# A change to a kernel

A Trainium2 kernel in raw Bass. Each change is traced through the code before it is run; then its result is given, and at the end why.

## The inputs

From the reference program:

~~~python
D_MODEL = 1024
BATCH = 1
SEQ = 256
DEPTH = 1
D_A = D_MODEL
K_A = 3
D_B = D_MODEL
K_B = 31
N_MEM = 256
N_HEADS = 4
HEAD_DIM = D_MODEL // N_HEADS
D_ATT = N_HEADS * HEAD_DIM
N_BRANCH = 3
D_FF = 2816
K_F = 3
EPS = 1e-6
IN_SPLITS = (3 * D_A, 3 * D_A + 2 * D_B, 3 * D_A + 2 * D_B + D_ATT)
D_IN = 3 * D_A + 2 * D_B + D_ATT + N_BRANCH * D_MODEL
DEPTH_2 = 2
GRID_W = 64
HEAD_DIM_2 = 64
Q_BLOCK = 128
ROPE_THETA = 10000.0
A_HEADS = 8
A_KV_HEADS = 2
B_HEADS = 8
B_Q_RANK = 384
B_KV_RANK = 256
B_NOPE = 64
B_ROPE = 32
B_V = 64
C_HEADS = 16
C_WIN_ROWS = 8
C_WIN_COLS = 16
D_FF_2 = 4 * D_MODEL
A_Q = A_HEADS * HEAD_DIM_2
A_KV = A_KV_HEADS * HEAD_DIM_2
EVEN_SPLITS = (A_Q, A_Q + A_KV, A_Q + 2 * A_KV, A_Q + 2 * A_KV + B_Q_RANK,
               A_Q + 2 * A_KV + B_Q_RANK + B_KV_RANK)
EVEN_IN = A_Q + 2 * A_KV + B_Q_RANK + B_KV_RANK + B_ROPE
MIX_WIDTH = A_HEADS * HEAD_DIM_2 + B_HEADS * B_V
C_WIDTH = C_HEADS * HEAD_DIM_2
N_EVEN = (DEPTH_2 + 1) // 2
def setup_inputs(seed=0):
    out = dict(first_inputs(seed))
    for name, value in second_inputs(seed + 1).items():
        if name != "x":
            out[name + "_2"] = value
    return out
def setup_inputs(seed=0):
    import zlib
    import numpy as np
    out = dict(_drawn_inputs(seed))
    spreads = {}
    factors = {'norm_mem_g': 8.0,
     'b_gate': 8.0,
     'conv_b_bias': 3.004,
     'ln_b_g': 6.469,
     'ln_b_b': 6.22,
     'norm_ffn_g': 3.825,
     'norm_mix_2': 3.0,
     'ev_a_q_norm_2': 8.0,
     'ev_a_k_norm_2': 8.0,
     'ev_b_q_norm_2': 8.0,
     'ev_b_kv_norm_2': 8.0,
     'od_rpb_2': 5.035}
    for name, (base, spread) in spreads.items():
        noise = np.random.default_rng([zlib.crc32(name.encode()), seed]).standard_normal(out[name].shape)
        drawn = base * np.exp(spread * noise) if base else spread * noise
        out[name] = __import__('jax').numpy.asarray(drawn.astype(out[name].dtype))
    for name, factor in factors.items():
        out[name] = (out[name] * factor).astype(out[name].dtype)
    return out
~~~

## The kernel

This version passes the check below. Parts that the changes do not touch are left out, as marked.

~~~python
from contextlib import ExitStack
import concourse.bass as bass
from concourse import mybir
F32 = mybir.dt.float32
F32R = mybir.dt.float32r
ACT = mybir.ActivationFunctionType
ALU = mybir.AluOpType
AX = mybir.AxisListType
P = 128
S = 256
T = S // P
D = 1024
KD = D // P
EPS = 1e-6
R = 3
# ... lines 16 to 21 stand in the diff
D_FF2 = 4096
FP = D_FF2 // 256
MEM_HEADS, MEM_HD = 4, 256
A_HEADS, A_KV, B_HEADS, HD = 8, 2, 8, 64
B_NOPE, B_ROPE = 64, 32
B_QK = B_NOPE + B_ROPE
B_Q_RANK, B_KV_RANK = 384, 256
EV_IN = 1440
Z_K, Z_V, Z_CQ, Z_CKV, Z_KR = 512, 640, 768, 1152, 1408
C_HEADS = 16
GRID_W = 64
RPB_H, RPB_W = 15, 31
NEG = -1.0e30
V_CONVB, V_CONVA, V_MIX, V_MEM, V_GATE, V_CBIAS, V_LNG, V_LNB, V_FFN = 0, 31, 34, 35, 36, 39, 40, 41, 42
V_MIX2, V_FFN2, V_LAT, NV = 43, 45, 47, 48
G_UGQ, G_KV, G_CVB, G_GATE, G_AO, G_ATT, G_BO, G_WO = 0, 12, 20, 32, 44, 48, 52, 56
G_FFN1 = 60
G_EV = G_FFN1 + 3 * FG
G_UQ, G_UKV, G_EVO = G_EV + 8, G_EV + 11, G_EV + 12
G_F2A = G_EVO + 4
G_QK = G_F2A + 2 * FP
G_V, G_ODO = G_QK + 8, G_QK + 12
G_F2B = G_ODO + 4
G_END = G_F2B + 2 * FP
LOW4 = {0: 1, 1: 1, 2: 1, 3: 1}
HIGH4 = {4: 1, 5: 1, 6: 1, 7: 1}
HEADS16 = {2: 8, 3: 8, **HIGH4}
PHASES = [
    ("setup", {0: 1}), ("n_mix", LOW4), ("ugq", {1: 4, 2: 4}), ("setup2", {3: 1}), ("n_mem", LOW4),
    ("kv", {**LOW4, **HIGH4}), ("cvb", {0: 4, 1: 4, 2: 4}), ("gate", {0: 4, 1: 4, 2: 4}),
# ... lines 52 to 60 stand in the diff
    count, uses = [0] * 8, {}
    for name, used in PHASES:
        uses[name] = list(count)
        for bank, n in used.items():
            count[bank] += n
    return uses
USES = earlier_bank_uses()
NORMS = ["n_mix", "n_mem", "n_ffn", "fin1", "n_mix2a", "n_ffn2a", "n_mix2b", "n_ffn2b", "fin2"]
TNORMS = ["n_mix", "n_mem", "n_ffn", "n_mix2a", "n_ffn2a", "n_mix2b", "n_ffn2b"]
TGAIN = [V_MIX, V_MEM, V_FFN, V_MIX2, V_FFN2, V_MIX2 + 1, V_FFN2 + 1]
def two_blocks(nc, d, out):
    with ExitStack() as ctx:
        def sb(name, shape, dt=F32):
            return ctx.enter_context(nc.sbuf_tensor(name, shape, dt))
        def sem(name):
            return ctx.enter_context(nc.semaphore(name))
# ... lines 77 to 79 left out
        p_hi = sb("p_hi", [P, KD * S], F32R)
        p_lo = sb("p_lo", [P, KD * S], F32R)
# ... lines 82 to 84 left out
        xn = sb("xn", [P, T, D])
# ... lines 86 to 90 left out
        UP = K_B - 1 + S
        misc = sb("misc", [P, KD * UP + KD * S])
# ... lines 93 to 98 left out
        ps = ctx.enter_context(nc.psum_tensor("ps", [P, 8, BW], F32))
# ... lines 100 to 108 left out
        def gain(row, c):
            return vec[:, c * NV + row:c * NV + row + 1]
        def bank(b, a=0, z=BW):
            return ps[:, b, a:z]
# ... lines 113 to 116 left out
        conv = misc[:, KD * UP:KD * UP + KD * S]
# ... lines 118 to 134 left out
        unit_hi, unit_lo = (q_hi, p_hi), (q_lo, p_lo)
        PT = slice(UNIT, UNIT + T * S)
        bsc = misc[:, 0:1024].rearrange("p (b t n) -> p b t n", b=2, t=T)
        raw_in = [sem(f"raw_in{r}") for r in range(R)]
        hi_ready = sem("hi_ready")
        lo_ready = sem("lo_ready")
        slot_used = sem("slot_used")
        bank_read = [sem(f"bank_read{b}") for b in range(8)]
        mem_in, x_in, vec_in, cwf_in = sem("mem_in"), [sem(f"x_in{t}") for t in range(T)], sem("vec_in"), sem("cwf_in")
        gain_in, rope_in, rpb_in = sem("gain_in"), sem("rope_in"), sem("rpb_in")
        const_ready = sem("const_ready")
# ... lines 146 to 152 stand in the diff
                                                 sem("ln_hi"), sem("ln_lo"))
        mg, mg_hi, mg_lo = sem("mg"), sem("mg_hi"), sem("mg_lo")
        at_s, at_max, at_nm, at_e = sem("at_s"), sem("at_max"), sem("at_nm"), sem("at_e")
        at_rs, at_p, at_t, at_h, at_v = sem("at_rs"), sem("at_p"), sem("at_t"), sem("at_h"), sem("at_v")
        qk_hi, qk_lo, v_hi, v_lo, v_zero = sem("qk_hi"), sem("qk_lo"), sem("v_hi"), sem("v_lo"), sem("v_zero")
        o_hi = sem("o_hi")
        f_y, f_c, f_s, f_u, f_hi, f_lo = sem("f_y"), sem("f_c"), sem("f_s"), sem("f_u"), sem("f_hi"), sem("f_lo")
        f2_r, f2_sq, f2_hi, f2_lo = sem("f2_r"), sem("f2_sq"), sem("f2_hi"), sem("f2_lo")
        fin_x, rows_done = sem("fin_x"), sem("rows_done")
        norm_sum, ln_dg, ln_bc = sem("norm_sum"), sem("ln_dg"), sem("ln_bc")
        h_sq, h_ss, h_ms, h_r, h_n = sem("h_sq"), sem("h_ss"), sem("h_ms"), sem("h_r"), sem("h_n")
        l_sq, l_ms, l_r, l_x, l_tr, l_hi = sem("l_sq"), sem("l_ms"), sem("l_r"), sem("l_x"), sem("l_tr"), sem("l_hi")
        rope_a, rope_b, ev_tr, bias_step = sem("rope_a"), sem("rope_b"), sem("ev_tr"), sem("bias_step")
        out_done = sem("out_done")
# ... lines 167 to 172 left out
        def heads_even():
# ... lines 174 to 177 left out
            rows = (slice(0, B_QK),) * 2
# ... lines 179 to 195 left out
        def unit_parts(u, unit, H):
            hi_part, lo_part = unit_sides(u, H)
            qk = []
# ... lines 199 to 206 left out
        def _(sp):
# ... lines 208 to 210 left out
            def load(g, src, kk, i=0):
# ... lines 212 to 214 left out
                sp.dma_start(raw[:, g % R, 0:kk * n].rearrange("p (k n) -> p k n", k=kk),
                             src).then_inc(raw_in[g % R], 16)
            def cols(w, c0):
                return d[w].rearrange("(k p) n -> p k n", p=P)[:, :, bass.ds(c0, 256)]
            def rows(w, k0, kk):
# ... lines 220 to 278 left out
        def _(pool):
# ... lines 280 to 287 left out
            nc.gpsimd.memset(uglu[:, :, 0:K_B - 1], 0.0).then_inc(glu, 1)
# ... lines 289 to 296 left out
            def lower(places):
                for src, up, low in places:
                    last = nc.gpsimd.tensor_tensor(out=low, in0=src, in1=up.bitcast(F32), op=ALU.subtract)
                return last
            def attention(name):
                units, H, u0, n0, scale, biased, k = ATT[name]
                if H == 1:
                    for part, u in (("qk", 0), ("v", 0), ("qk", 1), ("qk", 2), ("v", 1), ("qk", 3), ("v", 2), ("v", 3)):
                        pool.wait_ge(qk_hi if part == "qk" else v_hi, u + 1)
                        qk, v = unit_parts(u, units[u], H)
                        if part == "qk":
                            lower(qk).then_inc(qk_lo, 1)
                        else:
                            lower([v]).then_inc(v_lo, 1)
                        if part == "qk" and u == 3:
# ... lines 312 to 315 left out
                for i in range(-H - 1, H * len(units) + 2):
# ... lines 317 to 320 left out
                    if i >= 2 and (i - 2) % H == 0 and (i - 2) // H < len(units):
                        u = (i - 2) // H
                        pool.wait_ge(v_hi, u0 + u + 1)
# ... lines 324 to 329 stand in the diff
            pool.dma_start(gfin, d["norm_final_g"].partition_broadcast(P)).then_inc(gain_in, 16)
            pool.dma_start(gq, d["gq"].partition_broadcast(P)).then_inc(rope_in, 16)
            pool.dma_start(gk, d["gk"].partition_broadcast(P)).then_inc(rope_in, 16)
# ... lines 333 to 339 left out
            attention("att2")
# ... lines 341 to 343 left out
            for half in range(2):
                src = bass.AP(d["rpb_rev"].tensor, (5 - half) * RPB_W + 15 - 63,
                              [[1, GRID_W], [RPB_H * RPB_W, C_HEADS], [1, 219]])
                pool.dma_start(rpb[64 * half:64 * half + 64], src).then_inc(rpb_in, 16)
            pool.wait_ge(rpb_in, 32)
            steps = 0
            for h in range(C_HEADS):
# ... lines 351 to 353 left out
                for c0, base, sign in ((0, 8, 1), (16, 7 - 16, -1)):
                    for half in range(2):
                        part = bias[64 * half:64 * half + 64, h, :, c0:c0 + 48]
                        pool.wait_ge(bias_step, steps)
# ... lines 358 to 361 left out
                pool.wait_ge(bias_step, steps)
# ... lines 363 to 367 left out
        def _(act):
            def hi(g, i=0):
                if isinstance(i, int):
                    g, i = g + R * i, 0
                    if g >= G_END:
                        return
                act.wait_ge(raw_in[g % R], 16 * (g // R + 1) + 16 * i)
                if g >= R:
                    act.wait_ge(slot_used, g - R + 1 + R * i)
                nc.scalar.activation(whi[:, g % R, :], raw[:, g % R, :], ACT.Copy).then_inc(hi_ready, 1)
            def squares(name, src, ready=None):
                n = NORMS.index(name)
                for b in range(2 * T):
                    if ready:
                        ready(b)
                    t, m = b // 2, b % 2
                    half = slice(BW * m, BW * m + BW)
                    last = nc.scalar.activation(xn[:, t, half], src[:, t, half], ACT.Square,
                                                accum_out=ss[:, T * n + t, m:m + 1])
                    if m:
                        last.then_inc(norm_sq, 1)
            def norm_upper(name, dst):
                m = TNORMS.index(name)
                for c in range(KD):
                    act.wait_ge(norm_tr, 4 * m + c // 2 + 1)
                    nc.scalar.activation(dst[:, c * S:(c + 1) * S], bank(c // 2, c % 2 * S, c % 2 * S + S), ACT.Copy,
                                         scale=gain(TGAIN[m], c)).then_inc(norm_hi, 1)
# ... lines 395 to 413 left out
            def attention(name, late=None):
                units, H, u0, n0, scale, biased, k = ATT[name]
                N = H * len(units)
                for i in range(N + 3):
# ... lines 418 to 420 left out
                    if i < N:
# ... lines 422 to 424 left out
                        for t in range(T):
                            src = bsc[:, i % 2, t, :] if biased else bank(i % 2, t * S, t * S + S)
# ... lines 427 to 443 left out
                for b in range(4):
                    nc.scalar.activation(p_hi[:, BW * b:BW * (b + 1)], bank(4 + b), ACT.Copy).then_inc(o_hi, 1)
            act.dma_start(vec_rows, d["vecs"]).then_inc(vec_in, 16)
            act.dma_start(mem_rows, d["mem"].rearrange("(t p) n -> p t n", p=P)).then_inc(mem_in, 16)
# ... lines 448 to 456 stand in the diff
            U = USES["ugq"]
            with act.Fori(0, 4) as i:
                hi(G_UGQ + 3, i)
                act.wait_ge(slot_used, G_UGQ + 2 + 3 * i)
                act.wait_ge(glu, i + 1)
# ... lines 462 to 489 left out
            with act.Fori(0, 4) as i:
                for j in range(3):
                    act.wait_ge(slot_used, G_GATE + j + 1 + 3 * i)
# ... lines 493 to 508 left out
            nc.scalar.activation(ln_sqs, conv, ACT.Square).then_inc(ln_sq, 1)
            attention("att1")
            act.wait_ge(ln_z, 1)
            for c in range(KD):
                nc.scalar.activation(conv[:, c * S:(c + 1) * S], conv[:, c * S:(c + 1) * S], ACT.Silu,
                                     scale=gain(V_LNG, c), bias=gain(V_LNB, c)).then_inc(ln_y, 1)
                if c % 4 == 3:
                    act.wait_ge(ln_y, c + 1)
                    nc.scalar.activation(q_hi[:, 1024 * (c // 4):1024 * (c // 4) + 1024],
                                         conv[:, 1024 * (c // 4):1024 * (c // 4) + 1024], ACT.Copy).then_inc(ln_hi, 1)
# ... lines 519 to 521 left out
            for i in range(4):
                act.wait_ge(mg, 4 + i + 1)
                nc.scalar.activation(p_hi[:, BW * i:BW * (i + 1)], merged[:, BW * i:BW * (i + 1)],
                                     ACT.Copy).then_inc(mg_hi, 1)
# ... lines 526 to 533 stand in the diff
            hi(G_WO + 6)
            def last_tap(i, part, b, n):
                act.wait_ge(slot_used, n)
                if part and not isinstance(i, int):
                    act.wait_ge(f_u, i)
                for h in range(2):
                    dst = work[:, BW * part + S * h:BW * part + S * h + S]
                    c = 2 * FT + part * (FT // 2) + 2 * i + h
                    last = nc.scalar.activation(dst, bank(b, S * h, S * h + S), ACT.Copy, scale=cwf[:, bass.ds(c, 1)])
# ... lines 543 to 565 left out
            squares("n_mix2a", x, lambda b: act.wait_ge(fin_x, b // 2 + 1))
# ... lines 567 to 592 left out
            for c in range(5):
                nc.scalar.activation(p_hi[:, c * S:(c + 1) * S], bank(c // 2, c % 2 * S, c % 2 * S + S), ACT.Copy,
                                     scale=gain(V_LAT, c)).then_inc(l_hi, 1)
# ... lines 596 to 607 left out
            for i in range(11):
                act.wait_ge(ev_tr, i + 1)
                n, b = BW, i % 4
                if i < 2:
                    dst = qT_a[:, BW * i:BW * i + BW]
                elif i == 2:
                    dst, n = kT_a, S
                else:
                    reg = kreg if i < 7 else vreg
                    dst = reg[0:B_QK, BW * ((i - 3) % 4):BW * ((i - 3) % 4) + BW]
                src = ps[0:B_QK, b, :] if i > 2 else bank(b, 0, n)
                nc.scalar.activation(dst, src, ACT.Copy).then_inc(bank_read[b], 1)
                if i == 2:
                    zeros_beside_values((q_hi, q_lo, p_hi, p_lo))
                    for b in range(3):
                        act.wait_ge(bank_read[b], USES["ev_tr"][b] + 1)
                    queries_keys("att2", 0)
                    queries_keys("att2", 1)
# ... lines 626 to 632 stand in the diff
                if FP * k + n > 0:
                    act.wait_ge(f2_sq, FP * k + n + 3 * i)
                nc.scalar.activation(work[:, 0:BW], bank(slot), ACT.Relu).then_inc(f2_r, 1)
                hi(up + 3, 2 * i)
                act.wait_ge(f2_sq, FP * k + n + 1 + 3 * i)
                nc.scalar.activation(q_hi[:, BW * slot:BW * slot + BW], work[:, 1024:1536], ACT.Copy).then_inc(f2_hi, 1)
            def ffn2(k, g0):
# ... lines 640 to 644 left out
                with act.Fori(0, (FP - 1) // 3 - 1) as i:
# ... lines 646 to 658 left out
            for b in range(4):
                act.wait_ge(bank_read[b], USES["qk"][b] + 2)
            queries_keys("att3", 0)
            for i in range(3):
                hi(G_V + i + 3)
            def after_values():
                act.wait_ge(slot_used, G_V + 4)
                queries_keys("att3", 1)
# ... lines 667 to 669 left out
                zeros_beside_values((p_hi, p_lo))
                for b in range(4, 8):
                    act.wait_ge(bank_read[b], USES["v"][b] + 1)
            attention("att3", after_values)
# ... lines 674 to 680 stand in the diff
        @block.vector
        def _(dve):
            def lo(g, i=0):
                if isinstance(i, int):
                    g, i = g + R * i, 0
                    if g >= G_END:
                        return
                dve.wait_ge(hi_ready, g + 1 + R * i)
                nc.vector.tensor_tensor(wlo[:, g % R, :], raw[:, g % R, :], whi[:, g % R, :].bitcast(F32),
                                        ALU.subtract).then_inc(lo_ready, 1)
            def mean_square(n, t):
                c = T * n + t
                dve.wait_ge(norm_sq, c + 1)
                nc.vector.tensor_tensor(sm[:, c:c + 1], ss[:, c, 0:1], ss[:, c, 1:2], ALU.add).then_inc(norm_sum, 1)
                dve.wait_ge(norm_sum, c + 1)
                nc.vector.tensor_scalar(ms[:, c:c + 1], sm[:, c:c + 1], 1.0 / D, EPS, ALU.mult,
                                        ALU.add).then_inc(norm_ms, 1)
            def normalise(name, src, with_stats=True):
# ... lines 699 to 702 left out
                for t in range(T):
                    dve.wait_ge(norm_r, T * n + t + 1)
                    nc.vector.tensor_scalar(xn[:, t, :], src[:, t, :], rr[:, T * n + t:T * n + t + 1], None,
                                            ALU.mult).then_inc(norm_xn, 1)
            def norm_lower(name, hi_part, lo_part):
                m = TNORMS.index(name)
                for c in range(KD):
                    dve.wait_ge(norm_hi, KD * m + c // 2 * 2 + 2)
                    last = nc.vector.scalar_tensor_tensor(
                        out=lo_part[:, c * S:(c + 1) * S], in0=bank(c // 2, c % 2 * S, c % 2 * S + S),
                        scalar=gain(TGAIN[m], c), in1=hi_part[:, c * S:(c + 1) * S].bitcast(F32),
# ... lines 714 to 730 stand in the diff
                units, H, u0, n0, scale, biased, k = ATT[name]
                N = H * len(units)
                if name == "att3":
                    dve.wait_ge(bias_step, 5 * C_HEADS)
                for i in range(N + 3):
                    n = n0 + i
                    if i < N:
# ... lines 738 to 752 left out
                        nc.vector.tensor_scalar(att_nmax[:, pair], att_max[:, pair],
                                                -1.0 if biased else -scale(i), None, ALU.mult).then_inc(at_nm, 1)
                    if 1 <= i <= N:
# ... lines 756 to 760 left out
                        for t in range(T):
                            rows = prob[:, (i - 1) % 3, t, :]
                            last = nc.vector.tensor_scalar(rows, rows, att_rs[:, 16 * t + i - 1:16 * t + i], None,
                                                           ALU.mult)
# ... lines 765 to 771 left out
                        layer_norm_scales(i)
                for b in range(4):
                    dve.wait_ge(o_hi, 4 * k + b + 1)
                    nc.vector.tensor_tensor(p_lo[:, BW * b:BW * (b + 1)], bank(4 + b),
# ... lines 776 to 783 stand in the diff
            TAPS = K_B + 3
            def conv_part(c, base, part, glu_at):
                if part == 0:
                    dve.wait_ge(glu, glu_at)
                    nc.vector.tensor_copy(work[:, 0:UP], misc[:, bass.ds(c * UP, UP)]).then_inc(conv_tap, 1)
                    nc.vector.tensor_copy(work[:, UP:UP + K_B], vec[:, bass.ds(c * NV + V_CONVB, K_B)])\
                        .then_inc(conv_tap, 1)
                    dve.wait_ge(conv_tap, base + 2)
                for k in (range(0, 8), range(8, 16), range(16, 24), range(24, K_B))[part]:
                    src, w = work[:, k:k + S], work[:, UP + k:UP + k + 1]
                    if k < 2:
                        nc.vector.tensor_scalar(acc[k], src, w, None, ALU.mult).then_inc(conv_tap, 1)
                    else:
                        dve.wait_ge(conv_tap, base + k + 1)
                        nc.vector.scalar_tensor_tensor(out=acc[k % 2], in0=src, scalar=w, in1=acc[k % 2],
                                                       op0=ALU.mult, op1=ALU.add).then_inc(conv_tap, 1)
                if part == 3:
                    dve.wait_ge(conv_tap, base + TAPS - 1)
# ... lines 802 to 832 stand in the diff
                dve.wait_ge(bank_read[0], USES["cvb"][0] + 1 + i)
                dve.wait_ge(slot_used, G_CVB + 2 + 3 * i)
                nc.vector.tensor_tensor(gcv[:, :, K_A - 1:K_A - 1 + S], ps[:, 1, :].rearrange("p (b n) -> p b n", b=2),
                                        work[:, 832:1344].rearrange("p (b n) -> p b n", b=2),
                                        ALU.mult).then_inc(bank_read[1], 1)
                lo(G_CVB + 3, i)
                dve.wait_ge(bank_read[1], USES["cvb"][1] + 1 + i)
                for m in range(2 * K_A):
                    b, k = m % 2, K_A - 1 - m // 2
                    src = gcv[:, b, k:k + S]
                    w = vec[:, bass.ds(2 * NV * i + b * NV + V_CONVA + k, 1)]
                    dst = ca[:, b * S:(b + 1) * S]
                    if m < 2:
                        nc.vector.tensor_scalar(dst, src, w, None, ALU.mult).then_inc(ca_step, 1)
                    else:
                        dve.wait_ge(ca_step, 2 * K_A * i + m)
                        nc.vector.scalar_tensor_tensor(out=dst, in0=src, scalar=w, in1=dst, op0=ALU.mult,
                                                       op1=ALU.add).then_inc(ca_step, 1)
                lo(G_CVB + 4, i)
                dve.wait_ge(slot_used, G_CVB + 3 + 3 * i)
                dve.wait_ge(ca_step, 2 * K_A * i + 2 * K_A + 1)
                nc.vector.tensor_tensor(ca, bank(2), ca, ALU.mult).then_inc(bank_read[2], 1)
                lo(G_CVB + 5, i)
# ... lines 856 to 871 stand in the diff
            for i in range(4):
                dve.wait_ge(slot_used, G_AO + i + 1)
                nc.vector.tensor_tensor(merged[:, BW * i:BW * (i + 1)], bank(i), gate_of(0, i),
                                        ALU.mult).then_inc(bank_read[i], 1)
                lo(G_AO + i + 3)
# ... lines 877 to 879 left out
            def layer_norm_scales(i):
                if i == 3:
                    dve.wait_ge(ln_var, 1)
                    nc.vector.tensor_scalar(ln_v, bank(7, 0, T), EPS, None, ALU.add).then_inc(ln_ms, 1)
# ... lines 884 to 891 left out
            nc.vector.tensor_tensor(conv_t, conv_t, bank(3, 0, S).unsqueeze(1).to_broadcast([P, KD, S]),
                                    ALU.mult).then_inc(ln_z, 1)
            lo(G_ATT + 3)
            def merge(j, g0, count, between):
                for i in range(4):
                    dve.wait_ge(slot_used, g0 + i + 1)
                    nc.vector.tensor_tensor(gate_of(j, i), bank(i), gate_of(j, i), ALU.mult).then_inc(bank_read[i], 1)
                    dve.wait_ge(bank_read[i], USES[count][i] + 1)
                    nc.vector.tensor_tensor(merged[:, BW * i:BW * (i + 1)], merged[:, BW * i:BW * (i + 1)],
                                            gate_of(j, i), ALU.add).then_inc(mg, 1)
# ... lines 902 to 910 left out
            def merged_lower(i):
                dve.wait_ge(mg_hi, i + 1)
                nc.vector.tensor_tensor(p_lo[:, BW * i:BW * (i + 1)], merged[:, BW * i:BW * (i + 1)],
                                        p_hi[:, BW * i:BW * (i + 1)].bitcast(F32), ALU.subtract).then_inc(mg_lo, 1)
# ... lines 915 to 926 left out
            def other_taps(i, part, n):
                dve.wait_ge(f_y, n + 1)
                for m in range(4):
                    h, k = m % 2, 1 - m // 2
                    back = K_F - 1 - k
                    dst = work[:, BW * part + S * h + back:BW * part + S * h + S]
# ... lines 933 to 935 left out
                    last = nc.vector.scalar_tensor_tensor(out=dst, in0=bank(part, S * h, S * h + S - back), scalar=w,
# ... lines 937 to 939 left out
                last.then_inc(bank_read[part], 1)
            def gated(n):
                dve.wait_ge(f_s, n + 1)
                dve.wait_ge(bank_read[1], USES["ffn1"][1] + n + 1)
                nc.vector.tensor_tensor(work[:, 1536:2048], work[:, 1024:1536], work[:, 512:1024],
                                        ALU.mult).then_inc(f_u, 1)
            def u_lower(n):
                dve.wait_ge(f_hi, n + 1)
                nc.vector.tensor_tensor(q_lo[:, 0:BW], work[:, 1536:2048], q_hi[:, 0:BW].bitcast(F32),
                                        ALU.subtract).then_inc(f_lo, 1)
# ... lines 950 to 963 left out
            def final_norm(name, k):
                n = NORMS.index(name)
                dve.wait_ge(gain_in, 16 * (k + 1))
                for t in range(T):
                    dve.wait_ge(norm_r, T * n + t + 1)
                    nc.vector.scalar_tensor_tensor(out=x[:, t, :], in0=x[:, t, :], scalar=rr[:, 2 * n + t:2 * n + t + 1],
                                                   in1=gfin, op0=ALU.mult, op1=ALU.mult).then_inc(fin_x, 1)
# ... lines 971 to 984 left out
            nc.vector.tensor_scalar(lat[:, 2:4], lat[:, 2:4], 1.0 / B_KV_RANK, EPS, ALU.mult, ALU.add).then_inc(l_ms, 1)
            NH = A_HEADS + A_KV
# ... lines 987 to 991 left out
            nc.vector.tensor_reduce(out=hss, in_=misc[:, 640:1920].rearrange("p (h n) -> p h n", n=HD), axis=AX.X,
                                    op=ALU.add).then_inc(h_ss, 1)
            dve.wait_ge(h_ss, 1)
            nc.vector.tensor_scalar(hss, hss, 1.0 / HD, EPS, ALU.mult, ALU.add).then_inc(h_ms, 1)
            lo(G_EV + 10)
            for c in range(5):
                dve.wait_ge(l_hi, min(c // 2 * 2 + 2, 5))
                last = nc.vector.scalar_tensor_tensor(
# ... lines 1000 to 1005 left out
            for t in range(T):
                heads = z[:, t, 0:Z_V].rearrange("p (h n) -> p h n", h=NH)
                nc.vector.tensor_tensor(heads, heads, hr[:, NH * t:NH * t + NH].unsqueeze(2).to_broadcast([P, NH, HD]),
                                        ALU.mult).then_inc(h_n, 1)
            dve.wait_ge(h_n, 2)
            for t in range(T):
                for h0, nh, g in ((0, A_HEADS, gq), (A_HEADS, A_KV, gk)):
                    part = z[:, t, HD * h0:HD * (h0 + nh)].rearrange("p (h n) -> p h n", h=nh)
                    nc.vector.tensor_tensor(part, part, g.unsqueeze(1).to_broadcast([P, nh, HD]),
                                            ALU.mult).then_inc(h_n, 1)
            lo(G_UQ + 3)
            dve.wait_ge(h_n, 6)
            def rotate(part, nh, width, cos, sin, m1, m2, step, done, free=0, pairs=None):
                if free:
                    dve.wait_ge(done, free)
# ... lines 1021 to 1027 left out
                nc.vector.tensor_tensor(side(two, 1), side(part, 0), side(sin_b, 1), ALU.mult).then_inc(step[0], 1)
                dve.wait_ge(step[0], step[1])
                if nh == NH:
# ... lines 1031 to 1034 left out
                    part, one, two = part[:, A_HEADS:NH, :], one[:, A_HEADS:NH, :], two[:, A_HEADS:NH, :]
                nc.vector.tensor_tensor(part, one, two, ALU.add).then_inc(done, 1)
# ... lines 1037 to 1059 left out
                                      kvb[:, t, :].rearrange("p (h n) -> p h n", h=B_HEADS)[:, :, 0:B_NOPE])\
                    .then_inc(rope_b, 1)
            for i in range(1, 4):
                lo(G_UQ + i + 3)
# ... lines 1064 to 1070 stand in the diff
                if FP * k + n > 0:
                    dve.wait_ge(f2_lo, FP * k + n + 3 * i)
                nc.vector.tensor_tensor(work[:, 1024:1536], work[:, 0:BW], work[:, 0:BW], ALU.mult).then_inc(f2_sq, 1)
                lo(up + 3, 2 * i)
# ... lines 1075 to 1077 left out
            def ffn2(k, g0):
                group(k, 0, 0, g0)
                def three(i):
                    for j in range(3):
                        group(k, 1 + j, (1 + j) % 3, g0 + 1 + 2 * j, i)
                        lo(g0 + 5 + 2 * j, 2 * i)
                with dve.Fori(0, (FP - 1) // 3 - 1) as i:
# ... lines 1085 to 1087 left out
            residual_norm("n_mix2b", 3, G_QK)
            lo(G_QK + 2)
            for i in range(8):
                lo(G_QK + i + 3)
            for i in range(3):
                lo(G_V + i + 3)
            attention("att3")
# ... lines 1095 to 1101 stand in the diff
            final_norm("fin2", 1)
        @block.tensor
        def _(pe):
            def three_passes(dst, w_at, x_at, weights_first, first, last):
                (wh, wl), (xh, xl) = w_at, x_at
                for n, (w, a) in enumerate(((wh, xh), (wh, xl), (wl, xh))):
                    lhs, rhs = (w, a) if weights_first else (a, w)
                    ins = nc.tensor.matmul(dst, lhs, rhs, start=first and n == 0, stop=last and n == 2)
# ... lines 1110 to 1121 left out
            def to_rows(g, tiles, pair, k0, b0, nb, n, first, last, i=0, signal=False):
                pe.wait_ge(lo_ready, g + 1 + R * i)
                r = g % R
                for t in range(T):
                    for k in range(tiles):
                        at = S * (k0 + k) + P * t
                        for m in range(nb):
                            c0 = k * nb * n + m * n
                            ins = three_passes(bank(b0 + nb * t + m, 0, n), (whi[:, r, c0:c0 + n], wlo[:, r, c0:c0 + n]),
                                               [a[:, at:at + P] for a in pair], False,
                                               first and k == 0, last and k == tiles - 1)
                    if signal and t == 0:
                        ins.then_inc(rows_done, 1)
                ins.then_inc(slot_used, 1)
            def free(b, n):
                if n > 0:
                    pe.wait_ge(bank_read[b], n)
            def transpose_norm(name):
# ... lines 1140 to 1142 left out
                for t in range(T):
                    pe.wait_ge(norm_xn, T * m + t + 1)
                    for c in range(KD):
                        last = nc.tensor.transpose(bank(c // 2, c % 2 * S + P * t, c % 2 * S + P * t + P),
                                                   xn[:, t, P * c:P * c + P], ident[:, :])
                        if t == T - 1 and c % 2:
                            last.then_inc(norm_tr, 1)
# ... lines 1150 to 1157 left out
            def scores(name, i):
# ... lines 1159 to 1165 left out
                parts = unit_sides(u, H)
                rows, chunks = units[u]["rows"][h], units[u]["chunks"][h]
# ... lines 1168 to 1219 left out
            p_pair, q_pair = (p_hi, p_lo), (q_hi, q_lo)
# ... lines 1221 to 1228 left out
            def memory():
# ... lines 1230 to 1234 left out
                pe.wait_ge(glu, 5)
# ... lines 1236 to 1242 left out
            for phase, g0 in phases:
                if phase == "cvb":
                    memory()
                with pe.Fori(0, 4) as i:
                    for j in range(3):
                        if phase == "ugq" and j == 0:
                            pe.wait_ge(glu, 1 + i)
                        elif phase == "cvb" and j == 0:
                            pe.wait_ge(bank_read[0], USES["cvb"][0] + i)
                        else:
                            pe.wait_ge(bank_read[j], USES[phase][j] + i)
                        to_channels(g0 + j, j, p_pair, i)
            for i in range(4):
                free(i, USES["a_out"][i])
                if i == 0:
                    pe.wait_ge(an_lo, 4)
# ... lines 1259 to 1265 stand in the diff
                                        start=c == 0, stop=c == KD - 1)
            last.then_inc(ln_mean, 1)
            scores("att1", 1)
            attention("att1")
            free(3, USES["att_out"][3])
# ... lines 1271 to 1275 left out
            for i in range(4):
                free(i, USES["att_out"][i])
# ... lines 1278 to 1281 left out
            for i in range(4):
                free(i, USES["b_out"][i])
                to_channels(G_BO + i, i, q_pair)
            for b in range(4, 8):
                free(b, USES["w_o"][b])
            for i in range(4):
                pe.wait_ge(mg_lo, i + 1)
                to_rows(G_WO + i, 2, p_pair, 2 * i, 4, 2, BW, i == 0, i == 3, 0, i == 3)
            transpose_norm("n_ffn")
            def gate_up(n, g, i=0, after=None):
                for part in range(2):
                    if not after or part:
# ... lines 1294 to 1300 stand in the diff
                first = isinstance(i, int) and i == 0
                gate_up(1, G_FFN1 + 2, i)
                pe.wait_ge(f_lo, 1 + i)
                to_rows(G_FFN1 + 4, 2, q_pair, 0, 4, 2, BW, first, False, i)
            ffn1_round(0)
            with pe.Fori(1, FG - 1) as i:
                ffn1_round(i)
            pe.wait_ge(f_lo, FG)
            to_rows(G_EV - 1, 2, q_pair, 0, 4, 2, BW, False, True, 0, True)
            transpose_norm("n_mix2a")
            ready_low("n_mix2a")
            for b in (4, 5):
                free(b, USES["ev_in"][b])
# ... lines 1314 to 1331 left out
            for i in range(11):
# ... lines 1333 to 1336 left out
                for c in range(1 if i == 2 else 2):
                    for t in range(T):
                        at = slice(S * c + P * t, S * c + P * t + P)
                        if i < 2:
                            src = qrot[:, t, P * (2 * i + c):P * (2 * i + c) + P]
                        elif i == 2:
                            src = z[:, t, Z_K:Z_V]
                        else:
                            h = 2 * ((i - 3) % 4) + c
                            src = (qb if i < 7 else kf)[:, t, B_QK * h:B_QK * h + B_QK]
                        dst = ps[:, b, at] if i < 3 else ps[0:B_QK, b, at]
                        last = nc.tensor.transpose(dst, src, ident[:, :])
                last.then_inc(ev_tr, 1)
            for b in range(4):
                free(b, USES["att2"][b])
# ... lines 1352 to 1361 stand in the diff
                for b in range(4, 8):
                    free(b, USES[phase][b])
                def three(i):
                    for j in range(3):
                        to_channels(g0 + 1 + 2 * j, (1 + j) % 3, p_pair, 2 * i)
                        pe.wait_ge(f2_lo, FP * k + j + 1 + 3 * i)
                        to_rows(g0 + 2 + 2 * j, 2, q_pair, 2 * j, 4, 2, BW,
                                isinstance(i, int) and i == 0 and j == 0, False, 2 * i)
                three(0)
                with pe.Fori(1, (FP - 1) // 3) as i:
                    three(i)
                pe.wait_ge(f2_lo, FP * (k + 1))
                to_rows(g0 + 2 * FP - 1, 2, q_pair, 0, 4, 2, BW, False, True, 0, True)
            ffn2("ffn2a", 0, G_F2A, "n_ffn2a")
            transpose_norm("n_mix2b")
            for i in range(8):
                if i:
                    free(i % 4, USES["qk"][i % 4] + i // 4)
                to_channels(G_QK + i, i % 4, p_pair, 0, None if i else "n_mix2b")
            for b in range(4, 8):
                free(b, USES["v"][b])
            for i in range(4):
                if i == 3:
                    scores("att3", 0)
# ... lines 1386 to 1395 stand in the diff
    import numpy as np
    t = np.arange(S)
    pos = (t // GRID_W, t % GRID_W)
    parts = []
    for width in (HD // 2, B_ROPE // 2):
# ... lines 1401 to 1403 left out
        parts += [cos[0], cos[0], cos[1], cos[1], -sin[0], sin[0], -sin[1], sin[1]]
    return np.ascontiguousarray(np.concatenate(parts, axis=1).astype(np.float32))
def kernel(**inputs):
# ... lines 1407 to 1410 left out
    rows = [a["conv_b_w"][0], a["conv_a_w"][0], a["norm_mix_g"], a["norm_mem_g"], a["b_gate"].reshape(3, D),
# ... lines 1412 to 1414 left out
    ev_out = a["ev_w_out_2"][0]
# ... lines 1416 to 1436 left out
~~~

## The check

Each version is built for the chip and then run in the instruction-level simulator with its race detector on. The run must end, and the outputs must be finite and agree with the reference within bounds. A version can fail by a data race, a semaphore race, a deadlock, NaN or inf, wrong values, a read of memory that it has not written, or a refusal by the build. The simulator fills memory that was never written with NaN and refuses most reads of bytes that still belong to an earlier tile. The race detector takes semaphore waits and drains, with what follows from them, as order. Queue order serves between TensorE's matmuls and transposes, except in the row-tile case below; on another engine it does not order a compute instruction's write after an earlier compute instruction's read, whatever the distance. It also counts as data races, when nothing orders them, two engines on one PSUM bank and 32-partition quadrant, reads included; two matmuls from different row tiles of one tiling mode into one bank and quadrant; and two Pool instructions in which different Q7 cores both read or both write the same 16 partitions, the cores being counted from each operand's start partition. A wait on an engine's compute instruction covers its earlier compute instructions. Most reads of SBUF or PSUM bytes last written under another tensor's name are refused, padding included.

## Change 1, to the kernel above

~~~diff
--- before.py
+++ after.py
@@ -16,6 +16,7 @@
 SLOT = 2048
 BW = 512
 K_A, K_B, K_F = 3, 31, 3
+CONV_DVE = 2
 D_FF = 2816
 FG = D_FF // 256
 FT = 2 * D_FF // P
@@ -52,9 +53,9 @@
     ("a_out", LOW4), ("att1", {2: 2, 3: 2, **HIGH4}), ("att_out", LOW4), ("b_out", LOW4),
     ("w_o", HIGH4), ("n_ffn", LOW4), ("ffn1", {0: FG, 1: FG, **HIGH4}), ("n_mix2a", LOW4),
     ("ev_in", {0: 1, 1: 1, 2: 1, 3: 1, 4: 1, 5: 1}), ("lat", {0: 1, 1: 1, 2: 1}), ("uq", LOW4), ("ukv", HIGH4),
-    ("ev_tr", {0: 3, 1: 3, 2: 3, 3: 2}), ("att2", HEADS16), ("ev_out", HIGH4),
+    ("ev_tr", {0: 3, 1: 3, 2: 3, 3: 2}), ("att2", HEADS16), ("ev_out", LOW4),
     ("n_ffn2a", LOW4), ("ffn2a", HIGH4), ("n_mix2b", LOW4),
-    ("qk", {0: 2, 1: 2, 2: 2, 3: 2}), ("v", HIGH4), ("att3", HEADS16), ("od_out", HIGH4),
+    ("qk", {0: 2, 1: 2, 2: 2, 3: 2}), ("v", HIGH4), ("att3", HEADS16), ("od_out", LOW4),
     ("n_ffn2b", LOW4), ("ffn2b", HIGH4),
 ]
 def earlier_bank_uses():
@@ -146,7 +147,7 @@
         vec_tr = sem("vec_tr")
         norm_sq, norm_ms, norm_r = sem("norm_sq"), sem("norm_ms"), sem("norm_r")
         norm_xn, norm_tr, norm_hi = sem("norm_xn"), sem("norm_tr"), sem("norm_hi")
-        glu, conv_tap = sem("glu"), sem("conv_tap")
+        glu, conv_tap, pool_tap = sem("glu"), sem("conv_tap"), sem("pool_tap")
         ga_ready, ca_step, an_hi, an_lo = sem("ga_ready"), sem("ca_step"), sem("an_hi"), sem("an_lo")
         ln_mean, ln_ctr, ln_sq, ln_var = sem("ln_mean"), sem("ln_ctr"), sem("ln_sq"), sem("ln_var")
         ln_ms, ln_r, ln_z, ln_y, ln_hi, ln_lo = (sem("ln_ms"), sem("ln_r"), sem("ln_z"), sem("ln_y"),
@@ -324,6 +325,20 @@
                         lower([unit_parts(u, units[u], H)[1]]).then_inc(v_lo, 1)
             inverse_root(0)
             inverse_root(1)
+            steps = 0
+            for c in range(CONV_DVE, KD):
+                pool.wait_ge(glu, 2 + c // 2)
+                dst = conv[:, c * S:(c + 1) * S]
+                for k in range(K_B):
+                    src, w = misc[:, c * UP + k:c * UP + k + S], gain(V_CONVB + k, c)
+                    if k == 0:
+                        last = nc.gpsimd.tensor_scalar(dst, src, w, gain(V_CBIAS, c), ALU.mult, ALU.add)
+                    else:
+                        pool.wait_ge(pool_tap, steps)
+                        last = nc.gpsimd.scalar_tensor_tensor(out=dst, in0=src, scalar=w, in1=dst, op0=ALU.mult,
+                                                              op1=ALU.add)
+                    last.then_inc(pool_tap, 1)
+                    steps += 1
             attention("att1")
             inverse_root(2)
             pool.wait_ge(mg_lo, 4)
@@ -448,9 +463,9 @@
             squares("n_mix", x, lambda b: act.wait_ge(x_in[b // 2], 16))
             act.wait_ge(vec_tr, 1)
             nc.scalar.activation(vec[:, :], bank(0, 0, KD * NV), ACT.Copy).then_inc(bank_read[0], 1)
-            hi(0)
             act.wait_ge(bank_read[0], 1)
             norm_upper("n_mix", p_hi)
+            hi(0)
             hi(1)
             hi(2)
             squares("n_mem", mem_rows, lambda b: act.wait_ge(mem_in, 16))
@@ -526,8 +541,8 @@
                 hi(G_BO + i + 3)
             for i in range(3):
                 hi(G_WO + i + 3)
-            def after_product(name, phase, dst=None):
-                squares(name, x, lambda b: act.wait_ge(bank_read[4 + b], USES[phase][4 + b] + 1))
+            def after_product(name, phase, dst=None, b0=4):
+                squares(name, x, lambda b: act.wait_ge(bank_read[b0 + b], USES[phase][b0 + b] + 1))
                 if dst is not None:
                     norm_upper(name, dst)
             after_product("n_ffn", "w_o", p_hi)
@@ -626,7 +641,7 @@
             attention("att2")
             for i in range(3):
                 hi(G_EVO + i + 3)
-            after_product("n_ffn2a", "ev_out", p_hi)
+            after_product("n_ffn2a", "ev_out", p_hi, 0)
             hi(G_EVO + 6)
             def group(k, n, slot, up, i=0):
                 act.wait_ge(slot_used, up + 1 + 6 * i)
@@ -674,7 +689,7 @@
             hi(G_V + 6)
             for i in range(3):
                 hi(G_ODO + i + 3)
-            after_product("n_ffn2b", "od_out", p_hi)
+            after_product("n_ffn2b", "od_out", p_hi, 0)
             hi(G_ODO + 6)
             ffn2(1, G_F2B)
             after_product("fin2", "ffn2b")
@@ -714,17 +729,17 @@
                         op0=ALU.mult, op1=ALU.subtract)
                     if c % 2:
                         last.then_inc(bank_read[c // 2], 1)
-            def residual(name, k, g_end):
+            def residual(name, k, g_end, b0=4):
                 dve.wait_ge(rows_done, k + 1)
                 for b in range(4):
                     if b == 2:
                         mean_square(NORMS.index(name), 0)
                         dve.wait_ge(slot_used, g_end)
                     rows = x[:, b // 2, BW * (b % 2):BW * (b % 2) + BW]
-                    nc.vector.tensor_tensor(rows, rows, bank(4 + b), ALU.add).then_inc(bank_read[4 + b], 1)
+                    nc.vector.tensor_tensor(rows, rows, bank(b0 + b), ALU.add).then_inc(bank_read[b0 + b], 1)
                 mean_square(NORMS.index(name), 1)
-            def residual_norm(name, k, g_end):
-                residual(name, k, g_end)
+            def residual_norm(name, k, g_end, b0=4):
+                residual(name, k, g_end, b0)
                 normalise(name, x, False)
                 norm_lower(name, p_hi, p_lo)
             def attention(name):
@@ -776,8 +791,8 @@
                                             p_hi[:, BW * b:BW * (b + 1)].bitcast(F32),
                                             ALU.subtract).then_inc(bank_read[4 + b], 1)
             normalise("n_mix", x)
+            norm_lower("n_mix", p_hi, p_lo)
             lo(0)
-            norm_lower("n_mix", p_hi, p_lo)
             lo(1)
             lo(2)
             acc = [work[:, 320:576], work[:, 576:832]]
@@ -802,31 +817,29 @@
                     nc.vector.scalar_tensor_tensor(
                         out=conv[:, bass.ds(c * S, S)], in0=acc[0], scalar=vec[:, bass.ds(c * NV + V_CBIAS, 1)],
                         in1=acc[1], op0=ALU.add, op1=ALU.add).then_inc(conv_tap, 1)
-            def ugq(i, with_conv):
+            def ugq(i, parts=()):
                 lo(G_UGQ + 3, i)
-                if with_conv:
-                    conv_part(i - 1, TAPS * (i - 1), 0, 2)
                 dve.wait_ge(bank_read[1], USES["ugq"][1] + 1 + i)
                 sig = work[:, 832:1344].rearrange("p (b n) -> p b n", b=2)
                 dst = misc[:, bass.ds(2 * UP * i, 2 * UP)].rearrange("p (b n) -> p b n", b=2)[:, :, K_B - 1:UP]
                 nc.vector.tensor_tensor(dst, ps[:, 0, :].rearrange("p (b n) -> p b n", b=2), sig,
                                         ALU.mult).then_inc(glu, 1)
                 lo(G_UGQ + 4, i)
-                if with_conv:
-                    conv_part(i - 1, TAPS * (i - 1), 1, 0)
-                    conv_part(i - 1, TAPS * (i - 1), 2, 0)
+                for part in parts[:1]:
+                    conv_part(0, 0, part, 2)
                 lo(G_UGQ + 5, i)
-                if with_conv:
-                    conv_part(i - 1, TAPS * (i - 1), 3, 0)
-            ugq(0, False)
+                for part in parts[1:]:
+                    conv_part(0, 0, part, 2)
+            ugq(0)
             normalise("n_mem", mem_rows)
-            with dve.Fori(1, 3) as i:
-                ugq(i, True)
-            ugq(3, False)
+            ugq(1, (0, 1))
+            ugq(2, (2, 3))
+            ugq(3)
             norm_lower("n_mem", q_hi, q_lo)
             for i in range(8):
                 lo(G_KV + 3 + i)
-                conv_part(2 + i // 4, TAPS * (2 + i // 4), i % 4, 5)
+                if i % 2:
+                    conv_part(1, TAPS, i // 2, 2)
             gcv = work[:, 1344:1860].rearrange("p (b n) -> p b n", b=2)
             ca = work[:, 1860:2372]
             def branch_a(i):
@@ -856,16 +869,11 @@
                 dve.wait_ge(an_hi, i + 1)
                 nc.vector.tensor_tensor(q_lo[:, bass.ds(BW * i, BW)], ca, q_hi[:, bass.ds(BW * i, BW)].bitcast(F32),
                                         ALU.subtract).then_inc(an_lo, 1)
-            with dve.Fori(0, 2) as i:
-                for j in range(2):
-                    branch_a(2 * i + j)
-                    for part in (2 * j, 2 * j + 1):
-                        conv_part(i + 4, TAPS * 4 + TAPS * i, part, 5)
-            with dve.Fori(0, 2) as i:
-                for j in range(6):
-                    lo(G_GATE + 3 + j, 2 * i)
-                    if j in (0, 2, 3, 5):
-                        conv_part(i + 6, TAPS * 6 + TAPS * i, (0, 2, 3, 5).index(j), 5)
+            with dve.Fori(0, 4) as i:
+                branch_a(i)
+            with dve.Fori(0, 4) as i:
+                for j in range(3):
+                    lo(G_GATE + 3 + j, i)
             conv_t = conv.rearrange("p (c n) -> p c n", c=KD)
             def gate_of(j, i):
                 return gates[:, j * KD * S + BW * i:j * KD * S + BW * (i + 1)]
@@ -1064,7 +1072,7 @@
             attention("att2")
             for i in range(3):
                 lo(G_EVO + i + 3)
-            residual_norm("n_ffn2a", 2, G_EVO + 4)
+            residual_norm("n_ffn2a", 2, G_EVO + 4, 0)
             lo(G_EVO + 6)
             def group(k, n, slot, up, i=0):
                 dve.wait_ge(f2_r, FP * k + n + 1 + 3 * i)
@@ -1095,7 +1103,7 @@
             lo(G_V + 6)
             for i in range(3):
                 lo(G_ODO + i + 3)
-            residual_norm("n_ffn2b", 4, G_ODO + 4)
+            residual_norm("n_ffn2b", 4, G_ODO + 4, 0)
             lo(G_ODO + 6)
             ffn2(1, G_F2B)
             residual("fin2", 5, G_END)
@@ -1259,7 +1267,8 @@
                 if i == 3:
                     scores("att1", 0)
                 to_channels(G_AO + i, i, q_pair)
-            pe.wait_ge(conv_tap, (K_B + 3) * KD)
+            pe.wait_ge(conv_tap, (K_B + 3) * CONV_DVE)
+            pe.wait_ge(pool_tap, K_B * (KD - CONV_DVE))
             free(7, USES["att1"][7])
             for c in range(KD):
                 last = nc.tensor.matmul(bank(7, 0, S), mean_w[:, :], conv[:, S * c:S * c + S],
@@ -1294,7 +1303,6 @@
                         free(part, USES["ffn1"][part] + n + i)
                     to_channels(g + part, part, p_pair, i, after if part == 0 else None)
             gate_up(0, G_FFN1, 0, "n_ffn")
-            pe.wait_ge(f_lo, 1)
             for b in range(4, 8):
                 free(b, USES["ffn1"][b])
             def ffn1_round(i):
@@ -1352,10 +1360,11 @@
             for i in range(2):
                 scores("att2", i)
             attention("att2")
-            for b in range(4, 8):
+            for b in range(4):
                 free(b, USES["ev_out"][b])
             for i in range(4):
-                to_rows(G_EVO + i, 2, p_pair, 2 * i, 4, 2, BW, i == 0, i == 3, 0, i == 3)
+                free(4 + i, USES["att2"][4 + i] + 1)
+                to_rows(G_EVO + i, 2, p_pair, 2 * i, 0, 2, BW, i == 0, i == 3, 0, i == 3)
             transpose_norm("n_ffn2a")
             def ffn2(phase, k, g0, after):
                 to_channels(g0, 0, p_pair, 0, after)
@@ -1386,10 +1395,11 @@
                     scores("att3", 1)
                 to_rows(G_V + i, 2, p_pair, 2 * i, 4, 2, BW, i == 0, i == 3)
             attention("att3")
-            for b in range(4, 8):
+            for b in range(4):
                 free(b, USES["od_out"][b])
             for i in range(4):
-                to_rows(G_ODO + i, 2, p_pair, 2 * i, 4, 2, BW, i == 0, i == 3, 0, i == 3)
+                free(4 + i, USES["att3"][4 + i] + 1)
+                to_rows(G_ODO + i, 2, p_pair, 2 * i, 0, 2, BW, i == 0, i == 3, 0, i == 3)
             transpose_norm("n_ffn2b")
             ffn2("ffn2b", 1, G_F2B, "n_ffn2b")
 def rope_table():
~~~

### Trace

1. The hunks, in order.
 - `CONV_DVE = 2` is a new constant.
 - In `PHASES`, `ev_out` and `od_out` move from `HIGH4` (banks 4-7) to `LOW4` (banks 0-3).
 - Semaphore `pool_tap` is new.
 - Pool: channels 2..7 of the 31-tap convolution run in `conv` (part of `misc`), reading `misc` and `vec`.
 - ACT: `hi(0)` moves behind `norm_upper("n_mix")`. `after_product` gains `b0`, which is 0 for two products.
 - DVE: `residual` and `residual_norm` gain `b0`. `lo(0)` moves behind `norm_lower`. `ugq` is unrolled and only channels 0 and 1 stay on DVE. `branch_a` and the gate loop become plain `Fori(0, 4)`.
 - PE: the mean waits on both counts, `pe.wait_ge(f_lo, 1)` goes, and the two output products write banks 0-3 behind per-bank waits.

2. Pool inputs. `pool.wait_ge(glu, 2 + c // 2)`: the memset gives glu 1, and trip i of `ugq` raises it to 2+i after writing channels 2i and 2i+1. c=2 waits for 3 (trip 1), c=4 for 4, c=7 for 5 (trip 3). The left pad comes from Pool's memset, which DVE's first `glu` waits and the Pool wait at 3 count. `vec` is written by ACT before its sigmoids. DVE waits on `bank_read[1]` before the glu increment, so glu>=3 carries the `vec` write too. All bytes read are written under the names `misc` and `vec`.

3. Pool operands and counts. The operands are SBUF fp32 with `[P, 1]` scalars, two of one dtype in the k=0 instruction. No PSUM is touched. Every operand starts at partition 0, so each Q7 core keeps its own 16 partitions. For c=2: k=0 raises `pool_tap` to 1, k=1 waits 1, k=30 waits 30 and leaves 31. c=3, k=0 writes another 256 columns, and its k=1 waits 32. The last count is 6*31=186, equal to `K_B * (KD - CONV_DVE)`. In-place accumulation is ordered by each tap's wait.

4. DVE's two channels. `conv_part(0, 0, ...)` runs parts 0,1 in `ugq(1)` and 2,3 in `ugq(2)`; 2 copies + 31 taps + 1 sum give 34. For c=1, odd i=1,3,5,7 give parts 0..3 with base 34 and end at 68 = 34*2. Is the copy into `work[:, 0:UP]` for c=1 ordered behind channel 0's reads? Part 3 of channel 0 waits for `base + TAPS - 1` = 33, so all taps are complete. `acc[0]` is rewritten only after `conv_tap` 36, which includes channel 0's sum. `glu_at=2` suffices, since both channels belong to trip 0.

5. Mean and its followers. PE waits `conv_tap` 68 and `pool_tap` 186 before reading `conv`. ACT's square and DVE's centring come behind `ln_mean`, so the order follows through PE. Can Pool's delay close a cycle? Pool's loop needs only glu up to 5. `normalise("n_mem")` between `ugq(0)` and `ugq(1)` needs `inverse_root(1)`, which precedes the loop. Pool's `attention("att1")` comes later, and nothing in the loop waits for it. No cycle.

6. Who overwrites the gated columns while Pool may still read them? DVE used to finish the convolution before the A-output merge. Now `merged[:, ...]` is written after only `slot_used`, with no wait on `pool_tap`. If `merged` shared the first part of `misc` this would race. Its definition is left out, so this stays a risk and not a finding.

7. `branch_a` lost the convolution parts between its calls, with their waits on `conv_tap`. Did those order the rewriting of `ca` after the last read by `subtract` into `q_lo`? The next call writes `gcv` with `.then_inc(bank_read[1], 1)` and then waits `dve.wait_ge(bank_read[1], ... + 1 + i)`. That increment comes from a DVE instruction later than the subtract, so the wait covers the subtract before taps m=0,1 write `ca`. And `gcv` itself? Trip i waits for `ca_step` at 6i+7 before its product, so all its taps have read it. At i=0, 1 and 3 the form is the same.

8. Weight loops. `lo(G_CVB + 3, i)`, `lo(G_CVB + 4, i)` and `lo(G_CVB + 5, i)` with R*i cover 12 groups. The gate loop gives G_GATE+3+j+3i, j=0..2, i=0..3, that is 35..46, and `lo(G_AO + i + 3)` continues at 47. `ugq` with a Python i resolves to G_UGQ+3+3i, the same groups as ACT's `Fori`. No group is skipped.

9. Moved `hi(0)` and `lo(0)`. `norm_upper` waits for `norm_tr` from PE transposes, which need `norm_xn`, no weights. `norm_lower` waits for `norm_hi`. Then `hi(0)` and `lo(0)` follow; nothing earlier waits for them.

10. Output products in banks 0-3. `free(b, USES["ev_out"][b])` waits for att2's 8 counted reads of banks 2 and 3. But `HEADS16` counts none for banks 0 and 1, where ACT's exponentials read `bank(i % 2, ...)`. Can PE's first `to_rows` hit those reads? Before it stands `free(4, USES["att2"][4] + 1)`. DVE increments `bank_read[4]` at the `p_lo` subtraction after `o_hi`, which ACT issues after every exponential. DVE's own score reads are earlier on DVE. Both are therefore complete. For att3, the same wait covers the DVE reads that fill `bsc`.

11. Operands of that product. `to_rows(..., 2 * i, 0, 2, BW, ...)` reads columns 512i..512i+511 of `p_hi` and `p_lo`, made from bank 4+i; the per-i wait is on exactly bank 4+i. t=0 writes banks 0,1 and t=1 banks 2,3. `rows_done` follows t=0 of i=3, and `residual` waits `slot_used` at g_end before b=2. So DVE never reads a bank PE is filling. Each bank gets one start, at i=0, k=0.

12. Counts downstream. `USES` is computed from `PHASES`; bank_read 0-3 gains 1 per product, and 4-7 loses 1. `after_product(..., 0)` waits `USES["ev_out"][b] + 1` on the bank `residual` increments. The n_ffn2a transposes wait `norm_xn`, later on DVE than all four additions, so bank reuse is safe. `ffn2` frees banks 4-7 at att2+1, already reached. od_out is alike.

13. Removed `pe.wait_ge(f_lo, 1)`. `gate_up(1, ...)` still frees both banks with `USES["ffn1"][part] + 1`, raised by DVE's `other_taps`, and `ffn1_round(0)` still waits `f_lo` at 1 before its `to_rows` reads `q_pair`. On `work`: could group 1's `last_tap` overwrite `work[512:1024]` before `gated(0)` reads it? `act.wait_ge(f_u, i)` guards it when i is a loop register. In later rounds `gate_up(1 + i)` starts with only `f_lo` >= i known, so the new first round has the same shape. Whether ACT passes group 1 as a plain int is in lines left out; a second risk remains.

14. Weighing. No printed line leads to a failure. Riskiest of the printed accesses is PE's write of banks 0 and 1 after the attentions, closed by `free(4 + i, USES["att2"][4 + i] + 1)`. The open doubts are the home of `merged` (step 6) and ACT's group 1 (step 13), both possible data races. A pass is forecast.

Verdict before the run: it passes the check (chance of passing: 75 in 100).

### Result

The version was refused by the build.

~~~text
ValueError: I-509: Engine Pool is invalid for TensorScalarPtr instruction. Must be DVE. A scalar_tensor_tensor runs only on the Vector engine (DVE), and the compiler refuses the program. Use nc.vector.scalar_tensor_tensor
  line 1444, in kernel: two_blocks(nc, aps, out)
  line 279, in two_blocks: @block.gpsimd
  line 338, in _: last = nc.gpsimd.scalar_tensor_tensor(out=dst, in0=src, scalar=w, in1=dst, op0=ALU.mult,
~~~

## Trying a fix

The message points at line 338: `nc.gpsimd.scalar_tensor_tensor` becomes a TensorScalarPtr instruction, which the build accepts only on DVE. The change added it for taps k=1..30 of channels 2..7. The k=0 `tensor_scalar` was traced before it without complaint, and no other printed Pool line uses the refused form. To keep the taps on Pool, the repair multiplies and adds in two instructions and takes 256 scratch columns. For channels 2..6 those of channel c+1 in `conv` serve, because their own k=0 overwrites them later; for channel 7 the finished channel 6's source in `misc` serves. Each product, sum and k=0 write must wait for the preceding step. A channel then counts 1 + 2*30 = 61, six count 366, so PE's wait must become `(2 * K_B - 1) * (KD - CONV_DVE)`. The taps stay on Pool, as the change intended.

~~~diff
--- before.py
+++ after.py
@@ -330,12 +330,18 @@
                 pool.wait_ge(glu, 2 + c // 2)
                 dst = conv[:, c * S:(c + 1) * S]
+                if c < KD - 1:
+                    prod = conv[:, (c + 1) * S:(c + 2) * S]
+                else:
+                    prod = misc[:, (c - 1) * UP:(c - 1) * UP + S]
                 for k in range(K_B):
                     src, w = misc[:, c * UP + k:c * UP + k + S], gain(V_CONVB + k, c)
+                    pool.wait_ge(pool_tap, steps)
                     if k == 0:
                         last = nc.gpsimd.tensor_scalar(dst, src, w, gain(V_CBIAS, c), ALU.mult, ALU.add)
                     else:
+                        nc.gpsimd.tensor_scalar(prod, src, w, None, ALU.mult).then_inc(pool_tap, 1)
+                        steps += 1
                         pool.wait_ge(pool_tap, steps)
-                        last = nc.gpsimd.scalar_tensor_tensor(out=dst, in0=src, scalar=w, in1=dst, op0=ALU.mult,
-                                                              op1=ALU.add)
+                        last = nc.gpsimd.tensor_tensor(out=dst, in0=dst, in1=prod, op=ALU.add)
                     last.then_inc(pool_tap, 1)
                     steps += 1
@@ -1269,5 +1275,5 @@
                 to_channels(G_AO + i, i, q_pair)
             pe.wait_ge(conv_tap, (K_B + 3) * CONV_DVE)
-            pe.wait_ge(pool_tap, K_B * (KD - CONV_DVE))
+            pe.wait_ge(pool_tap, (2 * K_B - 1) * (KD - CONV_DVE))
             free(7, USES["att1"][7])
             for c in range(KD):
~~~

The refused instruction is gone; its replacements use forms already present on Pool. Waits order every product behind the preceding sum, and the final count is 366 on both sides. Channel 6's source may be overwritten because its last tap has finished. What remains is what the refusal could have hidden: `merged` likely shares columns with `misc`, whose reading by Pool no longer precedes DVE's merge, and ACT's group 1 may meet `gated(0)` on `work`. Those doubts weigh noticeably. Chance of passing: 60 in 100.

The patched version passed the check.

The pass confirms that the split into `tensor_scalar` and `tensor_tensor` cures the fault for the check; the patched version was not run on a chip. The taps stay on Pool. Given up are the single instruction per tap, so that 366 Pool steps replace 186, and the first 256 columns of channel 6's source. A separate scratch tensor might also serve if SBUF has room for it; that was not run. The forecast guessed at left-out lines about `merged` and group 1; the run reported neither as a race.

## Why change 1 failed

The rule comes from the build's message: a `scalar_tensor_tensor` runs only on the Vector engine, and the build refuses it on Pool whatever its operands are. Before the change every printed call of that form was issued through `nc.vector`, the convolution's taps among them, so the rule was never touched.

On a chip. The build refuses this version, so no program exists and nothing reaches a chip.

The trace in hindsight. Step 3 states nothing false, but it left out the deciding question. It opens with "Pool operands and counts" and passes the instructions on dtype, memory and partitions: "The operands are SBUF fp32 with `[P, 1]` scalars". That Pool accepts the opcode itself was assumed. In the printed passing code the Pool compute calls are `memset` and `tensor_tensor`, while each printed `scalar_tensor_tensor` stands under `nc.vector`. That contrast marked the call as new for its engine, though only the build's rule makes it a refusal.

Step 14 went wrong: "No printed line leads to a failure" is false, since the refused Pool call is printed in the diff. It ranked the PE writes to banks 0 and 1 as riskiest and left Pool's new opcodes out of the weighing.

The count of step 3 holds for the change as written: 6*31 is 186, and c=2 ends at 31. The doubt of step 6 about `merged` was not shown to be a fault: the patched version still has Pool convolve channels 2 to 7 with no new wait before the merge, and passes. The dropped `pe.wait_ge(f_lo, 1)` of step 13 also stays dropped in it.

To carry over. When work moves from the Vector engine to Pool, check each instruction kind for its new engine before its operands: the build accepts `scalar_tensor_tensor` on the Vector engine only, while a `tensor_scalar` multiply and a `tensor_tensor` add passed on Pool.
